# A change to a kernel

A Trainium2 kernel in Tile. Each change is traced through the code before it is run; then its result is given, and at the end why.

## The inputs

From the reference program:

~~~python
D_MODEL = 1024
BATCH = 1
SEQ = 1024
DEPTH = 1
ATT_HEADS = 8
ATT_HEAD_DIM = D_MODEL // ATT_HEADS // 2
ATT_V_DIM = 2 * ATT_HEAD_DIM
ATT_WIDTH = ATT_HEADS * ATT_V_DIM
Q_BLOCK = 128
SSM_WIDTH = D_MODEL // 2
SSM_GROUP = 16
SSM_GROUPS = SSM_WIDTH // SSM_GROUP
SSM_STATE = 64
DT_MIN = 1e-3
DT_MAX = 1e-1
N_BRANCHES = 2
SPLIT_SIZES = [ATT_WIDTH] * 4 + [SSM_WIDTH] * 2 + [D_MODEL] * N_BRANCHES
IN_WIDTH = sum(SPLIT_SIZES)
EPS = 1e-5
kernel_name = 'hybrid_diffattn_s5_gated_block'
_first_inputs = setup_inputs
_narrow_inputs = setup_inputs
~~~

The reference program's inputs, by name, type and shape:

~~~text
x: float32 [1, 1024, 1024]
norm_g: float32 [1, 1024]
w_in: float32 [1, 1024, 7168]
lambda_q1: float32 [1, 64]
lambda_k1: float32 [1, 64]
lambda_q2: float32 [1, 64]
lambda_k2: float32 [1, 64]
subln_g: float32 [1, 128]
w_o_att: float32 [1, 1024, 1024]
ssm_lambda_re: float32 [1, 32, 64]
ssm_lambda_im: float32 [1, 32, 64]
ssm_log_dt: float32 [1, 32]
ssm_b_re: float32 [1, 32, 64, 16]
ssm_b_im: float32 [1, 32, 64, 16]
ssm_c_re: float32 [1, 32, 16, 64]
ssm_c_im: float32 [1, 32, 16, 64]
ssm_d: float32 [1, 32, 16]
w_glu: float32 [1, 512, 512]
b_glu: float32 [1, 512]
w_o_ssm: float32 [1, 512, 1024]
w_out: float32 [1, 1024, 1024]
final_g: float32 [1024]
~~~

## The kernel

This version passes the check below. Parts that the changes do not touch are left out, as marked.

~~~python
import math
from contextlib import ExitStack
import concourse.bass as bass
import concourse.tile as tile
from concourse import mybir
from concourse._compat import with_exitstack
from concourse.masks import make_identity
F32 = mybir.dt.float32
F32R = mybir.dt.float32r
I32 = mybir.dt.int32
AF = mybir.ActivationFunctionType
ALU = mybir.AluOpType
PSUM = bass.MemoryType.PSUM
BIG = 3.0e38
EPS = 1e-5
@with_exitstack
def kernel_body(
    ctx: ExitStack,
    tc: tile.TileContext,
    x: bass.AP,
    norm_g: bass.AP,
    w_in: bass.AP,
# ... lines 23 to 43 left out
):
# ... lines 45 to 47 left out
    D = x.shape[2]
    S = x.shape[1]
    H = 8
    NT = S // 128
    x2 = x[0]
    w_in2 = w_in[0]
    out2 = out[0]
    lambda_init = 0.8 - 0.6 * math.exp(-0.3 * 0)
    def dump(name, ap):
        if name in dbg:
            nc.sync.dma_start(out=dbg[name], in_=ap)
    const = ctx.enter_context(tc.tile_pool(name="const", bufs=1))
    wst = ctx.enter_context(tc.tile_pool(name="wst", bufs=2))
    psP = ctx.enter_context(tc.tile_pool(name="psP", bufs=2, space=PSUM))
    pctx = ExitStack()
    psS = pctx.enter_context(tc.tile_pool(name="psS", bufs=3, space=PSUM))
    psT = pctx.enter_context(tc.tile_pool(name="psT", bufs=2, space=PSUM))
    psO = pctx.enter_context(tc.tile_pool(name="psO", bufs=1, space=PSUM))
    atp = ctx.enter_context(tc.tile_pool(name="atp", bufs=1, side="right"))
    drm = ctx.enter_context(tc.tile_pool(name="drm", bufs=1, space=bass.MemoryType.DRAM))
    def a4(name, shape=(128, S), dt=F32):
        return atp.tile(list(shape), dt, tag="a4", name=name, bufs=8)
    hctx = ExitStack()
    htp = hctx.enter_context(tc.tile_pool(name="htp", bufs=1, side="right"))
    ident = const.tile([128, 128], F32, name="ident")
    make_identity(nc, ident)
    def rsqrt_tiny(pool, dst, m, n, nm):
        t = pool.tile([128, n], F32, tag=f"nt{n}", name=f"nt_{nm}")
        nc.vector.tensor_single_scalar(out=dst.bitcast(I32), in_=m.bitcast(I32), scalar=1, op=ALU.logical_shift_right)
        nc.vector.tensor_scalar(out=dst.bitcast(I32), in0=dst.bitcast(I32), scalar1=-1, scalar2=0x5F3759DF, op0=ALU.mult, op1=ALU.add)
        for _ in range(3):
            nc.vector.tensor_tensor(out=t, in0=dst, in1=dst, op=ALU.mult)
            nc.vector.scalar_tensor_tensor(out=t, in0=t, scalar=-0.5, in1=m, op0=ALU.mult, op1=ALU.mult)
            nc.vector.scalar_tensor_tensor(out=dst, in0=t, scalar=1.5, in1=dst, op0=ALU.add, op1=ALU.mult)
    def exp_exact(pool, dst, src, p, n, nm):
        def tl(k, dt=F32):
            return pool.tile([128, n], dt, tag=f"ex{k}{n}", name=f"ex{k}_{nm}")[:p]
# ... lines 85 to 88 left out
        MAG = 12582912.0
# ... lines 90 to 109 left out
    gcol = const.tile([128, 1], F32, name="gcol")
    nc.sync.dma_start(out=gcol, in_=subln_g.rearrange("o p -> p o"))
    gp = const.tile([128, 1], F32, name="gp")
    nc.vector.tensor_scalar(out=gp, in0=gcol, scalar1=0.5 * (1.0 - lambda_init), scalar2=None, op0=ALU.mult)
    neglam = const.tile([128, 1], F32, name="neglam")
    hTh = htp.tile([128, 8, S], F32R, name="hTh")
    hTl = htp.tile([128, 8, S], F32R, name="hTl")
    with tc.tile_pool(name="xw", bufs=2) as xw:
        xts = []
        for s in range(NT):
            xt = xw.tile([128, D], F32, name="xt", bufs=NT)
            nc.sync.dma_start(out=xt, in_=x2[s * 128:(s + 1) * 128, :])
            xts.append(xt)
        G = xw.tile([128, D], F32, name="G", bufs=1)
        nc.scalar.dma_start(out=G, in_=norm_g[0].partition_broadcast(128))
        for g in range(4):
            ss = xw.tile([128, 2], F32, name="ss")
            for j in range(2):
                xt = xts[2 * g + j]
                sq = xw.tile([128, D], F32, name=f"sq{j}", bufs=1)
# ... lines 130 to 133 left out
            ms = xw.tile([128, 2], F32, name="ms")
            nc.vector.tensor_scalar(out=ms, in0=ss, scalar1=1.0 / D, scalar2=EPS, op0=ALU.mult, op1=ALU.add)
            rs = xw.tile([128, 2], F32, name="rs")
            rsqrt_tiny(xw, rs, ms, 2, f"x{g}")
            for j in range(2):
                s = 2 * g + j
                xn = xw.tile([128, D], F32, name="xn")
                nc.vector.scalar_tensor_tensor(out=xn, in0=xts[s], scalar=rs[:, j:j + 1], in1=G, op0=ALU.mult, op1=ALU.mult)
                sl = slice(s * 128, (s + 1) * 128)
                for q in range(2):
                    kq = slice(4 * q, 4 * q + 4)
                    pt = psS.tile([128, 4, 128], F32, tag="S", name="ptx")
# ... lines 146 to 149 left out
        lt = [xw.tile([128, 64], F32, name=f"lam{i}", bufs=1) for i in range(4)]
        for t, src in zip(lt, (lambda_q1, lambda_k1, lambda_q2, lambda_k2)):
            nc.scalar.dma_start(out=t, in_=src[0].partition_broadcast(128))
        ls = xw.tile([128, 2], F32, name="ls", bufs=1)
# ... lines 154 to 156 left out
        le = xw.tile([128, 2], F32, name="le", bufs=1)
# ... lines 158 to 166 left out
    def raw(k):
        rpools.append(rpools.pop(0))
        return rpools[-1].tile([128, 8, 128], F32, name="wr", bufs=1).rearrange("p k c -> p (k c)").rearrange("p (k c) -> p k c", k=k)
    def wpool():
        wcount[0] += 1
        return wpools[wcount[0] % len(wpools)]
    def load_w(wap, c0, K=8, tiles=None):
        wp = wpool()
        wh, wl = tiles or (wp.tile([128, 8, 128], F32R, name="wh"), wp.tile([128, 8, 128], F32R, name="wl"))
        wh, wl = wh[:, :K], wl[:, :K]
        wr = raw(8)[:, :K]
        nc.sync.dma_start(out=wr, in_=wap[:, c0:c0 + 128].rearrange("(k p) c -> p k c", p=128))
        nc.scalar.activation(out=wh, in_=wr, func=AF.Copy)
        nc.gpsimd.tensor_tensor(out=wl, in0=wr, in1=wh.bitcast(F32), op=ALU.subtract)
        return wh, wl
    def proj(w, rh, rl, half, K=8):
        wh, wl = w
        ps = psP.tile([128, 512], F32, tag="P", name="pp")
        sl = slice(half * 512, (half + 1) * 512)
        for k in range(K):
            nc.tensor.matmul(ps, wh[:, k, :], rh[:, k, sl], start=(k == 0), stop=False)
            nc.tensor.matmul(ps, wh[:, k, :], rl[:, k, sl], start=False, stop=False)
            nc.tensor.matmul(ps, wl[:, k, :], rh[:, k, sl], start=False, stop=(k == K - 1))
        return ps
    v = nc.vector
    gp_ = nc.gpsimd
    def tt(eng, o, a, b, op):
        eng.tensor_tensor(out=o, in0=a, in1=b, op=op)
    scr = [None, 1024]
    def st(shape):
        n = math.prod(shape)
        if scr[1] + n > 1024:
            scr[:] = [a4("scr"), 0]
        a = scr[0][:, scr[1]:scr[1] + n]
        scr[1] += n
        if len(shape) == 2:
            a = a.rearrange("p (a b) -> p a b", b=shape[1])
        return a
    class Scratch:
        def tile(self, shape, dt, tag=None, name=None):
            a = st(shape[1:])
            return a if dt == F32 else a.bitcast(dt)
    SG = const.tile([128, 1], F32, name="SG")
    v.memset(SG[0:64], 1.0)
    v.memset(SG[64:128], -1.0)
    PR = const.tile([128, 32, 9], F32, name="PR")
    PI = const.tile([128, 32, 9], F32, name="PI")
    r8 = const.tile([128, 32], F32, name="r8")
    cr = const.tile([128, 32], F32, name="cr")
    ci = const.tile([128, 32], F32, name="ci")
    FC = const.tile([128, 32, 16], F32, name="FC")
    FS = const.tile([128, 32, 16], F32, name="FS")
    GC = const.tile([128, 32, 8], F32, name="GC")
    GS = const.tile([128, 32, 8], F32, name="GS")
    def s5_params():
        lre, lim = st([32]), st([32])
        for dst, src in ((lre, ssm_lambda_re), (lim, ssm_lambda_im)):
# ... lines 224 to 226 left out
            pt = psT.tile([128, 4, 128], F32, tag="T", name="ptl")
# ... lines 228 to 239 left out
        MAG = 12582912.0
        C1, C2 = 6.28125, 0.0019340515136718750
        C3 = 2.0 * math.pi - C1 - C2
        IT = 1.0 / (2.0 * math.pi)
# ... lines 244 to 249 left out
        A, AL, NN = st([8, 32]), st([8, 32]), st([8, 32])
# ... lines 251 to 262 left out
        HS, HC, SN = st([8, 32]), st([8, 32]), st([8, 32])
        sc = [(-1) ** k / math.factorial(2 * k + 1) for k in range(8)]
        cc = [(-1) ** k / math.factorial(2 * k) for k in range(8)]
        for dst, co in ((HS, sc), (HC, cc)):
# ... lines 267 to 272 left out
        CO = HC
# ... lines 274 to 278 left out
        for C, Sn, k0, steps in ((FC, FS, 1, 4), (GC, GS, 5, 3)):
# ... lines 280 to 305 left out
        for _ in range(2):
# ... lines 307 to 323 left out
    aD = drm.tile([H, 128, S], F32, name="aD")
    with ExitStack() as hs:
        hp = hs.enter_context(tc.tile_pool(name="hp", bufs=1))
        tn = hs.enter_context(tc.tile_pool(name="tn", bufs=3))
        E = hp.tile([128, S], F32, name="E")
        nc.gpsimd.iota(E, pattern=[[-1, S]], base=S - 128, channel_multiplier=1, allow_small_or_imprecise_dtypes=True)
        nc.vector.tensor_scalar(out=E, in0=E, scalar1=0.5, scalar2=None, op0=ALU.mult)
        nc.gpsimd.affine_select(out=E, in_=E, pattern=[[-1, S]], base=S - 128, channel_multiplier=1, compare_op=ALU.is_ge, fill=BIG)
        QL = hp.tile([128, S], F32R, name="QL")
        lo, hi = slice(0, 64), slice(64, 128)
        def d4(name, shape=(128, S), dt=F32):
            return hp.tile(list(shape), dt, tag="d4", name=name, bufs=4)
        hd = [dict() for _ in range(H + 1)]
        def hs_(b):
            return slice(b * 512, (b + 1) * 512)
        def z_half(h, b):
            d = hd[h]
            if b == 0:
                d["wz"] = load_w(w_in2, 3072 + h * 128)
                d["sz"] = hp.tile([128, S], F32, name="sz")
            sl, sz = hs_(b), d["sz"]
            ps = proj(d["wz"], hTh, hTl, b)
            nc.scalar.activation(out=sz[:, sl], in_=ps, func=AF.Tanh, scale=0.5)
            nc.vector.scalar_tensor_tensor(out=sz[:, sl], in0=sz[:, sl], scalar=1.0, in1=ps, op0=ALU.add, op1=ALU.mult)
        def v_half(h, b, tiles=None):
            d = hd[h]
            if b == 0:
                d["wv"] = load_w(w_in2, 2048 + h * 128, tiles=tiles)
                d["vT"] = hp.tile([128, S], F32, name="vT")
            nc.scalar.activation(out=d["vT"][:, hs_(b)], in_=proj(d["wv"], hTh, hTl, b), func=AF.Copy)
        def v_tr(h):
            d = hd[h]
            d["vh"] = hp.tile([128, 8, 128], F32R, name="vh")
            d["vl"] = hp.tile([128, 8, 128], F32R, name="vl")
            for b in range(2):
                pt = psT.tile([128, 4, 128], F32, tag="T", name="ptv")
                for j in range(4):
                    nc.tensor.transpose(pt[:, j, :], d["vT"][:, (4 * b + j) * 128:(4 * b + j + 1) * 128], ident)
                s4 = slice(4 * b, 4 * b + 4)
                nc.scalar.activation(out=d["vh"][:, s4, :], in_=pt, func=AF.Copy)
                nc.vector.tensor_tensor(out=d["vl"][:, s4, :], in0=pt, in1=d["vh"][:, s4, :].bitcast(F32), op=ALU.subtract)
        def k_half(h, b):
            d = hd[h]
            if b == 0:
                d["wk"] = load_w(w_in2, 1024 + h * 128)
                d["K0"] = hp.tile([128, S], F32R, name="K0", bufs=2)
                d["K1"] = hp.tile([128, S], F32R, name="K1", bufs=2)
            sl, K0, K1 = hs_(b), d["K0"], d["K1"]
            ps = proj(d["wk"], hTh, hTl, b)
            nc.scalar.activation(out=K0[lo, sl], in_=ps[lo], func=AF.Copy)
            nc.scalar.activation(out=K1[hi, sl], in_=ps[hi], func=AF.Copy)
            nc.vector.tensor_tensor(out=K0[hi, sl], in0=ps[lo], in1=K0[lo, sl].bitcast(F32), op=ALU.subtract)
            nc.vector.tensor_tensor(out=K1[lo, sl], in0=ps[hi], in1=K1[hi, sl].bitcast(F32), op=ALU.subtract)
        def q_half(h, b):
            d = hd[h]
            if b == 0:
                d["wq"] = load_w(w_in2, h * 128)
                d["Q0"] = hp.tile([128, S], F32R, name="QH0")
                d["Q1"] = hp.tile([128, S], F32R, name="QH1")
            sl, Q0, Q1 = hs_(b), d["Q0"], d["Q1"]
            ps = proj(d["wq"], hTh, hTl, b)
            nc.scalar.activation(out=Q0[lo, sl], in_=ps[lo], func=AF.Copy, scale=-0.125)
            nc.sync.dma_start(out=Q0[hi, sl].bitcast(F32), in_=Q0[lo, sl].bitcast(F32))
            nc.scalar.activation(out=Q1[hi, sl], in_=ps[hi], func=AF.Copy, scale=-0.125)
            nc.sync.dma_start(out=Q1[lo, sl].bitcast(F32), in_=Q1[hi, sl].bitcast(F32))
            nc.vector.scalar_tensor_tensor(out=QL[lo, sl], in0=ps[lo], scalar=-0.125, in1=Q0[lo, sl].bitcast(F32), op0=ALU.mult, op1=ALU.subtract)
            nc.vector.scalar_tensor_tensor(out=QL[hi, sl], in0=ps[hi], scalar=-0.125, in1=Q1[hi, sl].bitcast(F32), op0=ALU.mult, op1=ALU.subtract)
        def stage_a(h, i):
            d = hd[h]
            K = (i + 1) * 128
            qs = slice(i * 128, (i + 1) * 128)
            if i % 4 == 0:
                d["zz"] = d.get("zz", []) + [tn.tile([128, 4], F32, name="zz4")]
            P, Z = [], []
            for c, (QH, KK, hv) in enumerate(((d["Q0"], d["K0"], lo), (d["Q1"], d["K1"], hi))):
                t = hp.tile([128, S], F32, name=f"t{c}", bufs=2 - c)
                mns = []
                for k0 in range(0, K, 512):
                    k1 = min(K, k0 + 512)
                    ps = psS.tile([128, 512], F32, tag="S", name="ps")[:, 0:k1 - k0]
                    nc.tensor.matmul(ps, QH[:, qs], KK[:, k0:k1], start=True, stop=False)
                    nc.tensor.matmul(ps, QL[hv, qs], KK[hv, k0:k1], start=False, stop=True)
                    mn = tn.tile([128, 1], F32, name=f"mn{c}")
                    nc.vector.tensor_tensor_reduce(out=t[:, k0:k1], in0=ps, in1=E[:, S - K + k0:S - K + k1], op0=ALU.add, op1=ALU.min,
                                                   scale=1.0, scalar=mns[0] if mns else BIG, accum_out=mn)
                    mns.append(mn)
                mn = mns[-1]
                z = d["zz"][i // 4][:, i % 4:i % 4 + 1] if c == 0 else tn.tile([128, 1], F32, name="z1")
                nc.scalar.activation(out=t[:, :K], in_=t[:, :K], func=AF.Exp, scale=-1.0, bias=mn, accum_out=z)
                P.append(t)
                Z.append(z)
            rz = tn.tile([128, 1], F32, name="rz")
            nc.vector.reciprocal(out=rz, in_=Z[1])
            cf = tn.tile([128, 1], F32, name="cf")
            nc.vector.scalar_tensor_tensor(out=cf, in0=Z[0], scalar=neglam, in1=rz, op0=ALU.mult, op1=ALU.mult)
            nc.vector.scalar_tensor_tensor(out=P[0][:, :K], in0=P[1][:, :K], scalar=cf, in1=P[0][:, :K], op0=ALU.mult, op1=ALU.add)
            d["pd", i] = P[0]
        def stage_b(h, i):
            d = hd[h]
            pd = d.pop(("pd", i))
            if i % 2 == 0:
                al = d4 if i % 4 == 0 else a4
                d["dT"] = [tuple(al(n, (128, 4, 2, 128), F32R) for n in ("dTh", "dTl")) for b in range(1 + i // 4)]
            for b in range((i + 4) // 4):
                n = min(4, i + 1 - 4 * b)
                pt = psT.tile([128, 4, 128], F32, tag="T", name="ptd")
                for k in range(n):
                    kk = 4 * b + k
                    nc.tensor.transpose(pt[:, k, :], pd[:, kk * 128:(kk + 1) * 128], ident)
                dTh, dTl = (t[:, 0:n, i % 2, :] for t in d["dT"][b])
                nc.scalar.activation(out=dTh, in_=pt[:, :n, :], func=AF.Copy)
                nc.vector.tensor_tensor(out=dTl, in0=pt[:, :n, :], in1=dTh.bitcast(F32), op=ALU.subtract)
            if i % 2 == 1:
                p = i // 2
                if p % 2 == 0:
                    d["po"] = psO.tile([128, 4, 128], F32, tag="O", name="po")
                po = d["po"]
                c0 = 2 * (p % 2)
                for kk in range(i + 1):
                    j0 = 0 if kk < i else 1
                    dTh, dTl = (t[:, kk % 4, j0:2, :] for t in d["dT"][kk // 4])
                    o = po[:, c0 + j0:c0 + 2, :]
                    nc.tensor.matmul(o, d["vh"][:, kk, :], dTh, start=(kk == 0), stop=False)
                    nc.tensor.matmul(o, d["vl"][:, kk, :], dTh, start=False, stop=False)
                    nc.tensor.matmul(o, d["vh"][:, kk, :], dTl, start=False, stop=(kk == i))
        def stage_o(h, g):
            d = hd[h]
            zz4 = d["zz"][g]
            os_ = hp.tile([128, 4, 128], F32, name="os")
            nc.scalar.activation(out=os_, in_=d["po"], func=AF.Copy)
            pt = psT.tile([128, 4, 128], F32, tag="T", name="pto")
            for j in range(4):
                nc.tensor.transpose(pt[:, j, :], os_[:, j, :], ident)
            ss4 = tn.tile([128, 4], F32, name="ss4")
            for j in range(4):
                nc.scalar.activation(out=os_[:, j, :], in_=pt[:, j, :], func=AF.Square, accum_out=ss4[:, j:j + 1])
            m4 = tn.tile([128, 4], F32, name="m4")
            nc.vector.scalar_tensor_tensor(out=m4, in0=zz4, scalar=EPS, in1=zz4, op0=ALU.mult, op1=ALU.mult)
            nc.vector.scalar_tensor_tensor(out=m4, in0=ss4, scalar=1.0 / 128, in1=m4, op0=ALU.mult, op1=ALU.add)
            r4 = tn.tile([128, 4], F32, name="r4")
            rsqrt_tiny(tn, r4, m4, 4, f"o{h}{g}")
            on = hp.tile([128, 4, 128], F32, name="on")
            for j in range(4):
                nc.vector.tensor_scalar(out=on[:, j, :], in0=pt[:, j, :], scalar1=r4[:, j:j + 1], scalar2=None, op0=ALU.mult)
            pt = psT.tile([128, 4, 128], F32, tag="T", name="ptn")
            for j in range(4):
                nc.tensor.transpose(pt[:, j, :], on[:, j, :], ident)
            sl = hs_(g)
            if g == 0:
                d["aT"] = a4("aT")
            nc.vector.scalar_tensor_tensor(out=d["aT"][:, sl], in0=pt.rearrange("p a b -> p (a b)"), scalar=gp, in1=d["sz"][:, sl],
                                           op0=ALU.mult, op1=ALU.mult)
            nc.sync.dma_start(out=aD[h, :, sl], in_=d["aT"][:, sl])
        pre = [d4(n, (128, 8, 128), F32R) for n in ("dTh", "dTl")]
        k_half(0, 0)
        q_half(0, 0)
        v_half(0, 0, pre)
        k_half(0, 1)
        q_half(0, 1)
        v_half(0, 1)
        v_tr(0)
        for h in range(H):
            if h > 0:
                nc.vector.tensor_scalar(out=E, in0=E, scalar1=0.5, scalar2=None, op0=ALU.mult)
            fill = [lambda h=h, b=b: z_half(h, b) for b in range(2)]
            late = []
            if h + 1 < H:
                fill += [lambda h=h, b=b: v_half(h + 1, b) for b in range(2)]
                fill += [lambda h=h, b=b: k_half(h + 1, b) for b in range(2)]
                late = [lambda h=h, b=b: q_half(h + 1, b) for b in range(2)]
            for i in range(8):
                stage_a(h, i)
                if fill:
                    fill.pop(0)()
                if i == 7 and late:
                    late.pop(0)()
                if i >= 1:
                    stage_b(h, i - 1)
                if i == 4:
                    stage_o(h, 0)
            if late:
                late.pop(0)()
            stage_b(h, 7)
            stage_o(h, 1)
            if h + 1 < H:
                v_tr(h + 1)
    pctx.close()
    mctx = ExitStack()
    mp = mctx.enter_context(tc.tile_pool(name="mp", bufs=1))
    def m4(name, shape=(128, S), dt=F32):
        return mp.tile(list(shape), dt, tag="m4", name=name, bufs=4)
    def u4(name, shape=(128, S), dt=F32):
        return mp.tile(list(shape), dt, tag="u4", name=name, bufs=3)
    sctx = ExitStack()
    sp = sctx.enter_context(tc.tile_pool(name="sp", bufs=1))
    ps5 = sctx.enter_context(tc.tile_pool(name="ps5", bufs=1, space=PSUM))
    btags = {"ptc": "W", "ptW": "W", "pk": "K", "ptU": "U", "px": "X", "py": "Y", "pty": "Y"}
    def bank(name):
        if name == "ptu":
            return psP.tile([128, 4, 128], F32, tag="P", name=name)
        return ps5.tile([128, 4, 128], F32, tag=btags[name], name=name, bufs=2 if btags[name] == "Y" else 1)
    def s4(tag, bufs, shape=(128, S), name=None):
        return sp.tile(list(shape), F32, tag=tag, name=name or tag, bufs=bufs)
    def m2(tag, bufs, shape=(128, 4, 128), name=None):
        return sp.tile(list(shape), F32, tag=tag, name=name or tag, bufs=bufs)
    def bc16(a):
        return a.unsqueeze(2).to_broadcast([128, 32, 16])
    ga = []
    def ga_unit(m, al):
        wg = load_w(w_in2, 5120 + m * 128)
        t = al("ga")
        for b in range(2):
            sl = slice(b * 512, (b + 1) * 512)
            nc.scalar.activation(out=t[:, sl], in_=proj(wg, hTh, hTl, b), func=AF.Tanh, scale=0.5)
        ga.append(t)
    def u_unit(b):
        wu = load_w(w_in2, 4096 + b * 128)
        uT = u4("uT")
        for hf in range(2):
            nc.scalar.activation(out=uT[:, hf * 512:(hf + 1) * 512], in_=proj(wu, hTh, hTl, hf), func=AF.Copy)
        uv = uT.rearrange("p (c j) -> p j c", j=8)
        U = u4("U", (128, 8, 128))
        for q in range(2):
            pt = bank("ptu").rearrange("p a b -> p (a b)").rearrange("p (g j h) -> p g j h", g=8, j=4)
            for j in range(4):
                nc.tensor.transpose(pt[:, :, j, :], uv[:, 7 - (4 * q + j), :], ident)
            nc.scalar.activation(out=U[:, :, 64 * q:64 * q + 64], in_=pt.rearrange("p g j h -> p g (j h)"), func=AF.Copy)
        return U
    U = u_unit(0)
    BSX = s4("y1", 1, (128, 2, 32, 16), "BSX")
# ... lines 554 to 561 left out
    BB = s4("BB", 1, (128, 2, 32, 16))
# ... lines 563 to 567 left out
    dT = const.tile([128, 32], F32, tag="cr", name="dT")[0:16]
    nc.scalar.dma_start(out=dT, in_=ssm_d[0].rearrange("g h -> h g"))
    CT = s4("CT", 1, (128, 2, 32, 16))
# ... lines 571 to 574 left out
        pt = bank("ptc")
# ... lines 576 to 579 left out
    NTO = 2
    Toeps = [sp.tile([128, 4, 128], F32, name=f"Toep{i}") for i in range(NTO)]
# ... lines 582 to 587 left out
    def stage_p(i):
        d = sb[i]
        g0 = 4 * i
        gs = slice(g0, g0 + 4)
        def pw(a, o, n):
            return a[:, gs, o:o + n].unsqueeze(3).to_broadcast([128, 4, n, 16])
        def cb(a, n):
            return a[:, gs, :].unsqueeze(2).to_broadcast([128, 4, n, 16])
        W = m2("W", 2, (128, 4, 8, 16))
        tmp = m2("tw", 1, (128, 4, 8, 16))
        tt(v, W, cb(BB[:, 0], 8), pw(PR, 0, 8), ALU.mult)
        tt(gp_, tmp, cb(BB[:, 1], 8), pw(PI, 0, 8), ALU.mult)
        tt(v, W, W, tmp, ALU.add)
        pt = bank("ptW")
        for g in range(4):
            nc.tensor.transpose(pt[:, g, :], W[:, g].rearrange("p j h -> p (j h)"), ident)
        Win = m2("Win", 1)
        nc.scalar.activation(out=Win, in_=pt, func=AF.Copy)
        CA = sp.tile([128, 4, 9, 16], F32, name="CA", bufs=2)
        tmp = m2("tc", 1, (128, 4, 8, 16))
        v.tensor_copy(out=CA[:, :, 0, :], in_=CT[:, 0, gs, :])
        tt(v, CA[:, :, 1:9], cb(CT[:, 0], 8), pw(PR, 1, 8), ALU.mult)
        tt(v, tmp, cb(CT[:, 1], 8), pw(PI, 1, 8), ALU.mult)
        tt(v, CA[:, :, 1:9], CA[:, :, 1:9], tmp, ALU.add)
        pk = bank("pk")
        for g in range(4):
            nc.tensor.matmul(pk[0:16, g, :], BB[:, 0, g0 + g, :], CA[:, g, 0:8, :].rearrange("p t h -> p (t h)"), start=True, stop=True)
        Kt = m2("W", 2, name="Kt")[0:16]
        nc.scalar.activation(out=Kt, in_=pk[0:16], func=AF.Copy)
        Dd = m2("tc", 1, (128, 4, 128), name="Dd")[0:16, :, 0:16]
        tt(v, Dd, dT[:, gs].unsqueeze(2).to_broadcast([16, 4, 16]), ident[0:16, 0:16].unsqueeze(1).to_broadcast([16, 4, 16]), ALU.mult)
        tt(v, Kt[:, :, 0:16], Kt[:, :, 0:16], Dd, ALU.add)
        Toep = Toeps[i % NTO]
        for j in range(8):
            nc.sync.dma_start(out=Toep[16 * (7 - j):16 * (8 - j), :, 16 * j:128], in_=Kt[:, :, 0:128 - 16 * j])
        COS = m2("COS", 2, (128, 4, 8, 16))
        SIN = m2("SIN", 2, (128, 4, 8, 16))
        tcs = m2("tc", 1, (128, 4, 8, 16))
        tsn = m2("tw", 1, (128, 4, 8, 16), "tsn")
        def fine(a):
            return a[:, gs, :].unsqueeze(2).to_broadcast([128, 4, 8, 16])
        def coarse(a):
            return a[:, gs, :].unsqueeze(3).to_broadcast([128, 4, 8, 16])
        tt(v, COS, coarse(GC), fine(FC), ALU.mult)
        tt(v, tcs, coarse(GS), fine(FS), ALU.mult)
        tt(v, COS, COS, tcs, ALU.subtract)
        tt(gp_, SIN, coarse(GS), fine(FC), ALU.mult)
        tt(gp_, tsn, coarse(GC), fine(FS), ALU.mult)
        tt(gp_, SIN, SIN, tsn, ALU.add)
        COS, SIN = (t.rearrange("p g a b -> p g (a b)") for t in (COS, SIN))
        d.update(Win=Win, CA=CA, Toep=Toep, COS=COS, SIN=SIN)
    def stage_x(i):
        d = sb[i]
        g0 = 4 * i
        U, COS, SIN = Us[i // 2], d["COS"], d["SIN"]
        pt = bank("ptU")
        for g in range(4):
            nc.tensor.transpose(pt[:, g, :], U[:, 4 * (i % 2) + g, :], ident)
        UT = m2("UT", 2)
# ... lines 647 to 655 left out
        XP = m2("XP", 2)
# ... lines 657 to 669 left out
    def stage_y(i):
        d = sb[i]
        b, q = divmod(i, 2)
        UT, V, CA, Toep = d["UT"], d["V"], d["CA"], d["Toep"]
        if q == 0:
            y1s[b] = s4("y1", 1, (128, 8, 128))
        y1 = y1s[b]
        py = bank("py").rearrange("p a b -> p (a b)").rearrange("p (l g h) -> p l g h", l=8, g=4)
        for g in range(4):
            nc.tensor.matmul(py[:, :, g, :], UT[:, g, :], Toep[:, g, :], start=True, stop=False)
            nc.tensor.matmul(py[:, :, g, :], V[:, g, :], CA[:, g, 1:9, :].rearrange("p t h -> p (t h)"), start=False, stop=True)
        pyf = py.rearrange("p l g h -> p l (g h)")
        yq = y1[:, :, 64 * q:64 * q + 64]
        nc.scalar.activation(out=yq, in_=pyf, func=AF.Square, scale=math.sqrt(0.044715))
        v.scalar_tensor_tensor(out=yq, in0=yq, scalar=1.0, in1=pyf, op0=ALU.add, op1=ALU.mult)
        nc.scalar.activation(out=yq, in_=yq, func=AF.Tanh, scale=math.sqrt(2.0 / math.pi))
        v.scalar_tensor_tensor(out=yq, in0=yq, scalar=1.0, in1=pyf, op0=ALU.add, op1=ALU.mult)
        if q == 1:
            y = m4("yT")
            for r in range(2):
                pt = bank("pty")
                for l in range(4):
                    nc.tensor.transpose(pt[:, l, :], y1[:, 4 * r + l, :], ident)
                nc.scalar.activation(out=y.rearrange("p (c l) -> p l c", l=8)[:, 4 * r:4 * r + 4, :], in_=pt, func=AF.Copy, scale=0.5)
            yT[b] = y
    stage_p(0)
    for i in range(8):
# ... lines 697 to 703 left out
        ga_unit(i, a4)
    stage_y(7)
    sm = []
    def zs_unit(m, al):
        wz = load_w(w_in2, 4608 + m * 128)
        t = al("sm")
        for b in range(2):
            sl = slice(b * 512, (b + 1) * 512)
            ps = proj(wz, hTh, hTl, b)
            nc.scalar.activation(out=t[:, sl], in_=ps, func=AF.Tanh, scale=0.5)
            v.scalar_tensor_tensor(out=t[:, sl], in0=t[:, sl], scalar=1.0, in1=ps, op0=ALU.add, op1=ALU.mult)
        sm.append(t)
# ... lines 716 to 718 left out
    ps1 = ctx.enter_context(tc.tile_pool(name="ps1", bufs=6, space=PSUM))
    def bank(name):
        return ps1.tile([128, 4, 128], F32, tag="B", name=name)
    xp = mctx.enter_context(tc.tile_pool(name="xp", bufs=1))
    def x4(name, shape=(128, S), dt=F32):
        return xp.tile(list(shape), dt, tag="x4", name=name, bufs=NX)
    NX = 12
    def hl(pairs):
        class R:
            def __getitem__(self, idx):
                return pairs[idx[1]][:, idx[2]]
        return R()
    def split(src, nm, scale, al):
        th = al[0](nm + "h", dt=F32R)
        tl = al[1](nm + "l", dt=F32R)
        nc.scalar.activation(out=th, in_=src, func=AF.Copy, scale=scale)
        if scale == 1.0:
            gp_.tensor_tensor(out=tl, in0=src, in1=th.bitcast(F32), op=ALU.subtract)
        else:
            v.scalar_tensor_tensor(out=tl, in0=src, scalar=scale, in1=th.bitcast(F32), op0=ALU.mult, op1=ALU.subtract)
        return th, tl
    def load_w4(wap, c0):
        wp = wpool()
        t = [wp.tile([128, 8, 128], F32R, name=n).rearrange("p k c -> p (k c)").rearrange("p (k c) -> p k c", k=4) for n in ("wh", "wl")]
        wr = raw(4)
        nc.sync.dma_start(out=wr, in_=wap[:, c0:c0 + 256].rearrange("(k p) c -> p k c", p=128))
        nc.scalar.activation(out=t[0], in_=wr, func=AF.Copy)
        gp_.tensor_tensor(out=t[1], in0=wr, in1=t[0].bitcast(F32), op=ALU.subtract)
        return [tuple(a[:, :, q * 128:(q + 1) * 128] for a in t) for q in range(2)]
    wst2 = mctx.enter_context(tc.tile_pool(name="wst2", bufs=1))
    rpools.append(wst2)
    bgl = const.tile([128, 4], F32, name="bgl")
# ... lines 751 to 782 left out
    ap = actx.enter_context(tc.tile_pool(name="ap", bufs=1, side="right"))
    aT = []
# ... lines 785 to 789 left out
    for h in range(8):
        aH = ap.tile([128, S], F32R, name="aH", bufs=8)
        aL = ap.tile([128, S], F32R, name="aL", bufs=8)
# ... lines 793 to 800 left out
    MA = [x4, x4, m4, x4, m4, x4, u4, x4]
    wo_a = [a4, a4, a4, a4, a4, a4, a4, a4]
    w_out2 = w_out[0]
    def load_wo(q, n, al):
        th, tl = (f(nm, (128, 2, 512), F32R) for f, nm in zip(al, ("woh", "wol")))
        wr = raw(2)
        nc.sync.dma_start(out=wr, in_=w_out2[256 * q:256 * q + 256, n * 512:(n + 1) * 512].rearrange("(k p) c -> p k c", p=128))
        nc.scalar.activation(out=th, in_=wr, func=AF.Copy)
        gp_.tensor_tensor(out=tl, in0=wr, in1=th.bitcast(F32), op=ALU.subtract)
        return th, tl
# ... lines 811 to 825 left out
    fp = ctx.enter_context(tc.tile_pool(name="fp", bufs=1, side="right"))
# ... lines 827 to 829 left out
    for s in range(NT):
        t = fp.tile([128, D], F32, name="xr", bufs=NT)
        nc.scalar.dma_start(out=t, in_=x2[s * 128:(s + 1) * 128, :])
        xr.append(t)
    def f4(name, shape, dt):
        return fp.tile(list(shape), dt, tag="f4", name=name, bufs=8)
    for q in range(4):
        wo1.append(load_wo(q, 1, (f4, f4)))
    for n, wo in enumerate((wo0, wo1)):
        for s in range(NT):
# ... lines 840 to 848 left out
            if n == 1:
                ss = fp.tile([128, 1], F32, name="fss", bufs=2)
# ... lines 851 to 853 left out
                rs = fp.tile([128, 1], F32, name="frs", bufs=2)
# ... lines 855 to 858 left out
_INS = ["x", "norm_g", "w_in", "lambda_q1", "lambda_k1", "lambda_q2", "lambda_k2", "subln_g", "w_o_att",
        "ssm_lambda_re", "ssm_lambda_im", "ssm_log_dt", "ssm_b_re", "ssm_b_im", "ssm_c_re", "ssm_c_im",
        "ssm_d", "w_glu", "b_glu", "w_o_ssm", "w_out", "final_g"]
_OUTS = [((1, 1024, 1024), "float32")]
def kernel(**inputs):
# ... lines 864 to 870 left out
    for name in _INS:
        a = _np.ascontiguousarray(inputs[name])
        arrays[f"in_{name}_dram"] = a
        args.append(nc.dram_tensor(f"in_{name}_dram", a.shape, _mybir.dt.from_np(a.dtype), kind="ExternalInput").ap())
    for i, (shape, dtype) in enumerate(_OUTS):
        dt = _mybir.dt.from_np(_np.dtype(dtype))
        args.append(nc.dram_tensor(f"out_{i}_dram", shape, dt, kind="ExternalOutput").ap())
# ... lines 878 to 881 left out
_INS = ["x", "norm_g", "w_in", "lambda_q1", "lambda_k1", "lambda_q2", "lambda_k2", "subln_g", "w_o_att",
        "ssm_lambda_re", "ssm_lambda_im", "ssm_log_dt", "ssm_b_re", "ssm_b_im", "ssm_c_re", "ssm_c_im",
        "ssm_d", "w_glu", "b_glu", "w_o_ssm", "w_out", "final_g"]
_OUTS = [((1, 1024, 1024), "float32")]
~~~

## The check

Each version is built for the chip and then run in the instruction-level simulator with its race detector on. The run must end, and the outputs must be finite and agree with the reference within bounds. A version can fail by a data race, a semaphore race, a deadlock, NaN or inf, wrong values, a read of memory that it has not written, or a refusal by the build. The simulator fills memory that was never written with NaN and refuses most reads of bytes that still belong to an earlier tile. Tile gives a tile its slot at its first write; tiles of one tag take their slots in the order in which the code first writes them, while other ready work may be reordered; a deadlock over slots is found when the kernel is built.

## Change 1, to the kernel above

~~~diff
--- before.py
+++ after.py
@@ -71,11 +71,17 @@
     htp = hctx.enter_context(tc.tile_pool(name="htp", bufs=1, side="right"))
     ident = const.tile([128, 128], F32, name="ident")
     make_identity(nc, ident)
-    def rsqrt_tiny(pool, dst, m, n, nm):
+    def rsqrt_tiny(pool, dst, m, n, nm, e=None):
         t = pool.tile([128, n], F32, tag=f"nt{n}", name=f"nt_{nm}")
         nc.vector.tensor_single_scalar(out=dst.bitcast(I32), in_=m.bitcast(I32), scalar=1, op=ALU.logical_shift_right)
         nc.vector.tensor_scalar(out=dst.bitcast(I32), in0=dst.bitcast(I32), scalar1=-1, scalar2=0x5F3759DF, op0=ALU.mult, op1=ALU.add)
         for _ in range(3):
+            if e is not None:
+                e.tensor_tensor(out=t, in0=dst, in1=dst, op=ALU.mult)
+                e.tensor_tensor(out=t, in0=t, in1=m, op=ALU.mult)
+                e.tensor_scalar(out=t, in0=t, scalar1=-0.5, scalar2=1.5, op0=ALU.mult, op1=ALU.add)
+                e.tensor_tensor(out=dst, in0=t, in1=dst, op=ALU.mult)
+                continue
             nc.vector.tensor_tensor(out=t, in0=dst, in1=dst, op=ALU.mult)
             nc.vector.scalar_tensor_tensor(out=t, in0=t, scalar=-0.5, in1=m, op0=ALU.mult, op1=ALU.mult)
             nc.vector.scalar_tensor_tensor(out=dst, in0=t, scalar=1.5, in1=dst, op0=ALU.add, op1=ALU.mult)
@@ -190,6 +196,43 @@
         return ps
     v = nc.vector
     gp_ = nc.gpsimd
+    class Fill:
+        def __init__(self):
+            self.units = []
+            self.gen = None
+        def add(self, load, halves):
+            u = [load, halves, None]
+            self.units.append(u)
+        def _load(self, j):
+            if j < len(self.units) and self.units[j][2] is None:
+                self.units[j][2] = self.units[j][0]()
+        def _run(self):
+            j = 0
+            while True:
+                while j >= len(self.units):
+                    yield False
+                self._load(j)
+                _, halves, w = self.units[j]
+                for n, (b, done) in enumerate(halves):
+                    if n == len(halves) - 1:
+                        self._load(j + 1)
+                    ps = psP.tile([128, 512], F32, tag="P", name="pp")
+                    wh, wl = w
+                    sl = slice(b * 512, (b + 1) * 512)
+                    for k in range(8):
+                        for q, (a, r) in enumerate(((wh, hTh), (wh, hTl), (wl, hTh))):
+                            nc.tensor.matmul(ps, a[:, k, :], r[:, k, sl], start=(k == 0 and q == 0), stop=(k == 7 and q == 2))
+                            if k == 7 and q == 2:
+                                done(ps)
+                            yield True
+                j += 1
+        def __call__(self, n):
+            if self.gen is None:
+                self.gen = self._run()
+            for _ in range(n):
+                if not next(self.gen):
+                    return
+    F = Fill()
     def tt(eng, o, a, b, op):
         eng.tensor_tensor(out=o, in0=a, in1=b, op=op)
     scr = [None, 1024]
@@ -323,11 +366,11 @@
     s5_params()
     aD = drm.tile([H, 128, S], F32, name="aD")
     with ExitStack() as hs:
+        hs.enter_context(tc.manual_schedule(engines={mybir.EngineType.PE}))
         hp = hs.enter_context(tc.tile_pool(name="hp", bufs=1))
         tn = hs.enter_context(tc.tile_pool(name="tn", bufs=3))
         E = hp.tile([128, S], F32, name="E")
         nc.gpsimd.iota(E, pattern=[[-1, S]], base=S - 128, channel_multiplier=1, allow_small_or_imprecise_dtypes=True)
-        nc.vector.tensor_scalar(out=E, in0=E, scalar1=0.5, scalar2=None, op0=ALU.mult)
         nc.gpsimd.affine_select(out=E, in_=E, pattern=[[-1, S]], base=S - 128, channel_multiplier=1, compare_op=ALU.is_ge, fill=BIG)
         QL = hp.tile([128, S], F32R, name="QL")
         lo, hi = slice(0, 64), slice(64, 128)
@@ -336,82 +379,87 @@
         hd = [dict() for _ in range(H + 1)]
         def hs_(b):
             return slice(b * 512, (b + 1) * 512)
-        def z_half(h, b):
+        def z_unit(h):
+            d = hd[h]
+            def done(b, ps):
+                if b == 0:
+                    d["sz"] = hp.tile([128, S], F32, name="sz")
+                sl, sz = hs_(b), d["sz"]
+                nc.scalar.activation(out=sz[:, sl], in_=ps, func=AF.Tanh, scale=0.5)
+                nc.vector.scalar_tensor_tensor(out=sz[:, sl], in0=sz[:, sl], scalar=1.0, in1=ps, op0=ALU.add, op1=ALU.mult)
+            unit(3072 + h * 128, done)
+        def v_unit(h, **kw):
+            d = hd[h]
+            def done(b, ps):
+                if b == 0:
+                    d["vT"] = hp.tile([128, S], F32, name="vT")
+                nc.scalar.activation(out=d["vT"][:, hs_(b)], in_=ps, func=AF.Copy)
+            unit(2048 + h * 128, done, **kw)
+        def unit(c0, done, halves=(0, 1), load=None):
+            F.add(load or (lambda: load_w(w_in2, c0)), [(b, lambda ps, b=b: done(b, ps)) for b in halves])
+        def v_tr(h, b):
             d = hd[h]
             if b == 0:
-                d["wz"] = load_w(w_in2, 3072 + h * 128)
-                d["sz"] = hp.tile([128, S], F32, name="sz")
-            sl, sz = hs_(b), d["sz"]
-            ps = proj(d["wz"], hTh, hTl, b)
-            nc.scalar.activation(out=sz[:, sl], in_=ps, func=AF.Tanh, scale=0.5)
-            nc.vector.scalar_tensor_tensor(out=sz[:, sl], in0=sz[:, sl], scalar=1.0, in1=ps, op0=ALU.add, op1=ALU.mult)
-        def v_half(h, b, tiles=None):
-            d = hd[h]
-            if b == 0:
-                d["wv"] = load_w(w_in2, 2048 + h * 128, tiles=tiles)
-                d["vT"] = hp.tile([128, S], F32, name="vT")
-            nc.scalar.activation(out=d["vT"][:, hs_(b)], in_=proj(d["wv"], hTh, hTl, b), func=AF.Copy)
-        def v_tr(h):
-            d = hd[h]
-            d["vh"] = hp.tile([128, 8, 128], F32R, name="vh")
-            d["vl"] = hp.tile([128, 8, 128], F32R, name="vl")
-            for b in range(2):
+                d["vh"] = hp.tile([128, 8, 128], F32R, name="vh")
+                d["vl"] = hp.tile([128, 8, 128], F32R, name="vl")
+            if True:
                 pt = psT.tile([128, 4, 128], F32, tag="T", name="ptv")
                 for j in range(4):
                     nc.tensor.transpose(pt[:, j, :], d["vT"][:, (4 * b + j) * 128:(4 * b + j + 1) * 128], ident)
                 s4 = slice(4 * b, 4 * b + 4)
                 nc.scalar.activation(out=d["vh"][:, s4, :], in_=pt, func=AF.Copy)
                 nc.vector.tensor_tensor(out=d["vl"][:, s4, :], in0=pt, in1=d["vh"][:, s4, :].bitcast(F32), op=ALU.subtract)
-        def k_half(h, b):
-            d = hd[h]
-            if b == 0:
-                d["wk"] = load_w(w_in2, 1024 + h * 128)
-                d["K0"] = hp.tile([128, S], F32R, name="K0", bufs=2)
-                d["K1"] = hp.tile([128, S], F32R, name="K1", bufs=2)
-            sl, K0, K1 = hs_(b), d["K0"], d["K1"]
-            ps = proj(d["wk"], hTh, hTl, b)
-            nc.scalar.activation(out=K0[lo, sl], in_=ps[lo], func=AF.Copy)
-            nc.scalar.activation(out=K1[hi, sl], in_=ps[hi], func=AF.Copy)
-            nc.vector.tensor_tensor(out=K0[hi, sl], in0=ps[lo], in1=K0[lo, sl].bitcast(F32), op=ALU.subtract)
-            nc.vector.tensor_tensor(out=K1[lo, sl], in0=ps[hi], in1=K1[hi, sl].bitcast(F32), op=ALU.subtract)
-        def q_half(h, b):
-            d = hd[h]
-            if b == 0:
-                d["wq"] = load_w(w_in2, h * 128)
-                d["Q0"] = hp.tile([128, S], F32R, name="QH0")
-                d["Q1"] = hp.tile([128, S], F32R, name="QH1")
-            sl, Q0, Q1 = hs_(b), d["Q0"], d["Q1"]
-            ps = proj(d["wq"], hTh, hTl, b)
-            nc.scalar.activation(out=Q0[lo, sl], in_=ps[lo], func=AF.Copy, scale=-0.125)
-            nc.sync.dma_start(out=Q0[hi, sl].bitcast(F32), in_=Q0[lo, sl].bitcast(F32))
-            nc.scalar.activation(out=Q1[hi, sl], in_=ps[hi], func=AF.Copy, scale=-0.125)
-            nc.sync.dma_start(out=Q1[lo, sl].bitcast(F32), in_=Q1[hi, sl].bitcast(F32))
-            nc.vector.scalar_tensor_tensor(out=QL[lo, sl], in0=ps[lo], scalar=-0.125, in1=Q0[lo, sl].bitcast(F32), op0=ALU.mult, op1=ALU.subtract)
-            nc.vector.scalar_tensor_tensor(out=QL[hi, sl], in0=ps[hi], scalar=-0.125, in1=Q1[hi, sl].bitcast(F32), op0=ALU.mult, op1=ALU.subtract)
-        def stage_a(h, i):
+        def k_unit(h, **kw):
+            d = hd[h]
+            def done(b, ps):
+                if b == 0:
+                    d["K0"] = hp.tile([128, S], F32R, name="K0", bufs=2)
+                    d["K1"] = hp.tile([128, S], F32R, name="K1", bufs=2)
+                sl, K0, K1 = hs_(b), d["K0"], d["K1"]
+                nc.scalar.activation(out=K0[lo, sl], in_=ps[lo], func=AF.Copy)
+                nc.scalar.activation(out=K1[hi, sl], in_=ps[hi], func=AF.Copy)
+                nc.vector.tensor_tensor(out=K0[hi, sl], in0=ps[lo], in1=K0[lo, sl].bitcast(F32), op=ALU.subtract)
+                nc.vector.tensor_tensor(out=K1[lo, sl], in0=ps[hi], in1=K1[hi, sl].bitcast(F32), op=ALU.subtract)
+            unit(1024 + h * 128, done, **kw)
+        def q_unit(h, **kw):
+            d = hd[h]
+            def done(b, ps):
+                if b == 0:
+                    d["Q0"] = hp.tile([128, S], F32R, name="QH0")
+                    d["Q1"] = hp.tile([128, S], F32R, name="QH1")
+                sl, Q0, Q1 = hs_(b), d["Q0"], d["Q1"]
+                nc.scalar.activation(out=Q0[lo, sl], in_=ps[lo], func=AF.Copy, scale=-0.125 * 2 ** (h + 1))
+                nc.sync.dma_start(out=Q0[hi, sl].bitcast(F32), in_=Q0[lo, sl].bitcast(F32))
+                nc.scalar.activation(out=Q1[hi, sl], in_=ps[hi], func=AF.Copy, scale=-0.125 * 2 ** (h + 1))
+                nc.sync.dma_start(out=Q1[lo, sl].bitcast(F32), in_=Q1[hi, sl].bitcast(F32))
+                nc.vector.scalar_tensor_tensor(out=QL[lo, sl], in0=ps[lo], scalar=-0.125 * 2 ** (h + 1), in1=Q0[lo, sl].bitcast(F32), op0=ALU.mult, op1=ALU.subtract)
+                nc.vector.scalar_tensor_tensor(out=QL[hi, sl], in0=ps[hi], scalar=-0.125 * 2 ** (h + 1), in1=Q1[hi, sl].bitcast(F32), op0=ALU.mult, op1=ALU.subtract)
+            unit(h * 128, done, **kw)
+        def stage_a(h, i, c):
             d = hd[h]
             K = (i + 1) * 128
             qs = slice(i * 128, (i + 1) * 128)
-            if i % 4 == 0:
+            if i % 4 == 0 and c == 0:
                 d["zz"] = d.get("zz", []) + [tn.tile([128, 4], F32, name="zz4")]
-            P, Z = [], []
-            for c, (QH, KK, hv) in enumerate(((d["Q0"], d["K0"], lo), (d["Q1"], d["K1"], hi))):
-                t = hp.tile([128, S], F32, name=f"t{c}", bufs=2 - c)
-                mns = []
-                for k0 in range(0, K, 512):
-                    k1 = min(K, k0 + 512)
-                    ps = psS.tile([128, 512], F32, tag="S", name="ps")[:, 0:k1 - k0]
-                    nc.tensor.matmul(ps, QH[:, qs], KK[:, k0:k1], start=True, stop=False)
-                    nc.tensor.matmul(ps, QL[hv, qs], KK[hv, k0:k1], start=False, stop=True)
-                    mn = tn.tile([128, 1], F32, name=f"mn{c}")
-                    nc.vector.tensor_tensor_reduce(out=t[:, k0:k1], in0=ps, in1=E[:, S - K + k0:S - K + k1], op0=ALU.add, op1=ALU.min,
-                                                   scale=1.0, scalar=mns[0] if mns else BIG, accum_out=mn)
-                    mns.append(mn)
-                mn = mns[-1]
-                z = d["zz"][i // 4][:, i % 4:i % 4 + 1] if c == 0 else tn.tile([128, 1], F32, name="z1")
-                nc.scalar.activation(out=t[:, :K], in_=t[:, :K], func=AF.Exp, scale=-1.0, bias=mn, accum_out=z)
-                P.append(t)
-                Z.append(z)
+            QH, KK, hv = ((d["Q0"], d["K0"], lo), (d["Q1"], d["K1"], hi))[c]
+            t = hp.tile([128, S], F32, name=f"t{c}", bufs=2 - c)
+            mns = []
+            for k0 in range(0, K, 512):
+                k1 = min(K, k0 + 512)
+                ps = psS.tile([128, 512], F32, tag="S", name="ps")[:, 0:k1 - k0]
+                nc.tensor.matmul(ps, QH[:, qs], KK[:, k0:k1], start=True, stop=False)
+                nc.tensor.matmul(ps, QL[hv, qs], KK[hv, k0:k1], start=False, stop=True)
+                mn = tn.tile([128, 1], F32, name=f"mn{c}")
+                nc.vector.tensor_tensor_reduce(out=t[:, k0:k1], in0=ps, in1=E[:, S - K + k0:S - K + k1], op0=ALU.add, op1=ALU.min,
+                                               scale=0.5 ** (h + 1), scalar=mns[0] if mns else BIG, accum_out=mn)
+                mns.append(mn)
+            mn = mns[-1]
+            z = d["zz"][i // 4][:, i % 4:i % 4 + 1] if c == 0 else tn.tile([128, 1], F32, name="z1")
+            nc.scalar.activation(out=t[:, :K], in_=t[:, :K], func=AF.Exp, scale=-1.0, bias=mn, accum_out=z)
+            if c == 0:
+                d["a", i] = t, z
+                return
+            P, Z = zip(d.pop(("a", i)), (t, z))
             rz = tn.tile([128, 1], F32, name="rz")
             nc.vector.reciprocal(out=rz, in_=Z[1])
             cf = tn.tile([128, 1], F32, name="cf")
@@ -433,6 +481,8 @@
                 dTh, dTl = (t[:, 0:n, i % 2, :] for t in d["dT"][b])
                 nc.scalar.activation(out=dTh, in_=pt[:, :n, :], func=AF.Copy)
                 nc.vector.tensor_tensor(out=dTl, in0=pt[:, :n, :], in1=dTh.bitcast(F32), op=ALU.subtract)
+        def stage_v(h, i):
+            d = hd[h]
             if i % 2 == 1:
                 p = i // 2
                 if p % 2 == 0:
@@ -448,12 +498,18 @@
                     nc.tensor.matmul(o, d["vh"][:, kk, :], dTl, start=False, stop=(kk == i))
         def stage_o(h, g):
             d = hd[h]
-            zz4 = d["zz"][g]
             os_ = hp.tile([128, 4, 128], F32, name="os")
             nc.scalar.activation(out=os_, in_=d["po"], func=AF.Copy)
+            d["os"] = os_
+        def stage_o1(h, g):
+            d = hd[h]
+            zz4 = d["zz"][g]
+            os_ = d["os"]
             pt = psT.tile([128, 4, 128], F32, tag="T", name="pto")
             for j in range(4):
                 nc.tensor.transpose(pt[:, j, :], os_[:, j, :], ident)
+            on = hp.tile([128, 4, 128], F32, name="on")
+            nc.scalar.activation(out=on, in_=pt, func=AF.Copy)
             ss4 = tn.tile([128, 4], F32, name="ss4")
             for j in range(4):
                 nc.scalar.activation(out=os_[:, j, :], in_=pt[:, j, :], func=AF.Square, accum_out=ss4[:, j:j + 1])
@@ -461,10 +517,13 @@
             nc.vector.scalar_tensor_tensor(out=m4, in0=zz4, scalar=EPS, in1=zz4, op0=ALU.mult, op1=ALU.mult)
             nc.vector.scalar_tensor_tensor(out=m4, in0=ss4, scalar=1.0 / 128, in1=m4, op0=ALU.mult, op1=ALU.add)
             r4 = tn.tile([128, 4], F32, name="r4")
-            rsqrt_tiny(tn, r4, m4, 4, f"o{h}{g}")
-            on = hp.tile([128, 4, 128], F32, name="on")
+            rsqrt_tiny(tn, r4, m4, 4, f"o{h}{g}", nc.gpsimd)
             for j in range(4):
-                nc.vector.tensor_scalar(out=on[:, j, :], in0=pt[:, j, :], scalar1=r4[:, j:j + 1], scalar2=None, op0=ALU.mult)
+                nc.gpsimd.tensor_scalar(out=on[:, j, :], in0=on[:, j, :], scalar1=r4[:, j:j + 1], scalar2=None, op0=ALU.mult)
+            d["on"] = on
+        def stage_o3(h, g):
+            d = hd[h]
+            on = d["on"]
             pt = psT.tile([128, 4, 128], F32, tag="T", name="ptn")
             for j in range(4):
                 nc.tensor.transpose(pt[:, j, :], on[:, j, :], ident)
@@ -475,38 +534,58 @@
                                            op0=ALU.mult, op1=ALU.mult)
             nc.sync.dma_start(out=aD[h, :, sl], in_=d["aT"][:, sl])
         pre = [d4(n, (128, 8, 128), F32R) for n in ("dTh", "dTl")]
-        k_half(0, 0)
-        q_half(0, 0)
-        v_half(0, 0, pre)
-        k_half(0, 1)
-        q_half(0, 1)
-        v_half(0, 1)
-        v_tr(0)
+        w0 = {}
+        def first(n, fn, c0, tiles=None):
+            def load():
+                if n not in w0:
+                    w0[n] = load_w(w_in2, c0, tiles=tiles)
+                return w0[n]
+            return load
+        l0 = [(k_unit, first("k", k_unit, 1024)), (q_unit, first("q", q_unit, 0)), (v_unit, first("v", v_unit, 2048, pre))]
+        for b in range(2):
+            for fn, load in l0:
+                fn(0, halves=(b,), load=load)
         for h in range(H):
-            if h > 0:
-                nc.vector.tensor_scalar(out=E, in0=E, scalar1=0.5, scalar2=None, op0=ALU.mult)
-            fill = [lambda h=h, b=b: z_half(h, b) for b in range(2)]
-            late = []
             if h + 1 < H:
-                fill += [lambda h=h, b=b: v_half(h + 1, b) for b in range(2)]
-                fill += [lambda h=h, b=b: k_half(h + 1, b) for b in range(2)]
-                late = [lambda h=h, b=b: q_half(h + 1, b) for b in range(2)]
-            for i in range(8):
-                stage_a(h, i)
-                if fill:
-                    fill.pop(0)()
-                if i == 7 and late:
-                    late.pop(0)()
-                if i >= 1:
-                    stage_b(h, i - 1)
-                if i == 4:
-                    stage_o(h, 0)
-            if late:
-                late.pop(0)()
-            stage_b(h, 7)
-            stage_o(h, 1)
+                v_unit(h + 1)
+            z_unit(h)
             if h + 1 < H:
-                v_tr(h + 1)
+                k_unit(h + 1)
+                q_unit(h + 1)
+        F(144)
+        v_tr(0, 0)
+        v_tr(0, 1)
+        F(6)
+        NF = 6
+        for t in range(8 * H + 4):
+            h, i = divmod(t, 8)
+            h1, i1 = divmod(t - 1, 8)
+            if t < 8 * H:
+                stage_a(h, i, 0)
+            F(NF)
+            if t < 8 * H:
+                stage_a(h, i, 1)
+            F(NF)
+            if 1 <= t <= 8 * H:
+                stage_b(h1, i1)
+            F(NF)
+            if i == 1 and 0 < h < H:
+                v_tr(h, 0)
+            if i == 1 and h > 0:
+                stage_o1(h - 1, 1)
+            if i == 5:
+                stage_o1(h, 0)
+            if i == 7:
+                stage_o3(h, 0)
+            if i == 3 and h > 0:
+                stage_o3(h - 1, 1)
+            F(NF)
+            if i == 1 and 0 < h < H:
+                v_tr(h, 1)
+            if 1 <= t <= 8 * H:
+                stage_v(h1, i1)
+                if i1 in (3, 7):
+                    stage_o(h1, i1 // 4)
     pctx.close()
     mctx = ExitStack()
     mp = mctx.enter_context(tc.tile_pool(name="mp", bufs=1))
~~~

### Trace

1. Hunks, in order.
 - `rsqrt_tiny` gains `e`; the Newton steps may run on another engine, over tags `nt4`, `r4`, `m4`.
 - `Fill` emits projections one matmul at a time, using `psP` tag "P" (two banks).
 - `hs.enter_context(tc.manual_schedule(engines={mybir.EngineType.PE}))` holds TensorE to code order; E loses its halving.
 - Units z, v, k, q replace the half functions (tags `sz`, `vT`, `K0`, `K1`, `QH0`, `QH1`, the single tile `QL`); `v_tr` splits by b.
 - `stage_a` splits by c and scales by `0.5 ** (h + 1)`; `stage_v` splits from `stage_b`; `stage_o` becomes three parts, with `on` scaled on GpSimd.
 - A new loop over t has four `F(NF)` calls, NF = 6.

2. Newton on GpSimd. t = -0.5*dst*dst*m + 1.5, then dst = t*dst, as before. Operands `r4`, `m4`, `t` are SBUF tiles, and `on` is first copied out of PSUM by ScalarE. The Trainium skill's rule that GpSimd has no PSUM access is met.

3. E scaling. Q carries -0.125 * 2**(h+1), so (ps*2^(h+1) + E)*0.5^(h+1) = ps + E*0.5^(h+1). At h = 0 that is E/2, and at h = 7 E/256, matching the repeated halvings. BIG plus a score stays below the fp32 maximum, and 3e38/256 still drives the exponential to zero. Closed, if `scale` multiplies the op0 result.

4. Count of fill matmuls. One half is 8*3 = 24. The first six single-half units take 144, equal to `F(144)`, so k, q, v of head 0 are complete before `v_tr(0, 0)`. Afterwards head h has v(h+1), z(h), k(h+1), q(h+1), 48 each, 192 in all; eight values of t at 24 give 192. With the leading `F(6)`, the offset at the start of (h, i) is 6 + 24*i. Head 7 has only z. Supply exceeds need, and `yield False` ends it.

5. QL, one tile for all heads. q(h+1) half 0 finishes at offset 168: i = 6 starts at 150 and its third F reaches 168. Could it overwrite QL columns still needed? Half 0 is columns 0:512, read only for i = 0..3. Half 1 finishes at 192, the third F of i = 7, after both parts of `stage_a(h, 7)`. Readers precede writers in code, so dependencies order them correctly.

6. Q0/Q1, one slot each. The new Q at i = 6 must wait for `stage_a(h, 7)`. Meanwhile its P bank stays held, q half 1 takes the other bank, and the next user of the held bank is matmul 193, in the fourth F of i = 7. Both `stage_a(h, 7)` calls are earlier on TensorE, so no cycle.

7. `sz`, one slot. z(h+1) half 0 finishes at 72, in i = 2; it waits for `stage_o3(h, 1)` at i = 3. Half 1 ends at 96, the third F of i = 3. Matmul 97, which needs the bank of half 0, comes in the fourth F, after the `stage_o3` transposes. Closed by one call. Head 7 has no P matmul after z, so nothing stalls TensorE there.

8. `vT`, one slot (`hp` has bufs=1 and the name is unchanged). Take head 1.
 - vT(1) was written in head 0; its last readers are the transposes of `v_tr(1, 1)`.
 - v(2) half 0 is matmuls 1-24. i = 0 starts at 6 and reaches 12, 18, 24, 30; at 24 `done(0, ps)` emits the ScalarE copy into the new vT(2).
 - v(2) half 1 is matmuls 25-48; i = 1 reaches 36, 42, 48.
 - The code then places `v_tr(h, 0)`, next `F(NF)`, and only then `v_tr(h, 1)`.

9. Does that fourth F need something that `v_tr(1, 1)` frees? Its matmuls are 49-54, the start of z(1) half 0, with a new `psP.tile(..., tag="P")`. The two P banks hold v(2) half 0 and half 1. The first is released once ScalarE copies it into vT(2). That copy is the first write of vT(2), and needs the single slot held by vT(1). vT(1) is released when all its accesses are done, including the transposes of columns 512:1024 in `v_tr(1, 1)`.

10. Can order save it? On TensorE, `manual_schedule` names PE, so matmul 49 stays before `v_tr(1, 1)`. The Trainium skill also states that matmuls start and complete in program order. ScalarE may be reordered, but no other work supplies a vT slot. The chain is matmul 49 -> P bank -> copy to vT(2) -> vT slot -> `v_tr(1, 1)` -> matmul 49 in TensorE order. This is a closed cycle. Head 0 escapes because both `v_tr(0, b)` calls precede the loop; head 1 is the first to meet it.

11. Remaining slots, briefly. K has two slots, and the one reused belongs to a head whose `stage_a` is finished. `a4` takes pair, quad, aT per head, seven tiles, so aT(h) can outlive into i = 3 of the next head within eight slots. `vh`/`vl` are rewritten at i = 1, after `stage_v(h-1, 7)` at i = 0. `po` is copied by `stage_o` before the next group starts. The contents of `wpools` are left out and are not needed for the finding.

12. Weighing. Values and QL ordering hold, and Q and `sz` slots resolve just in time. The vT cycle involves only printed tags with two P banks and one vT slot, and holds on every schedule that keeps TensorE in code order. The slot allocation cannot progress, so the build should report a deadlock at head 1, before any simulated output.

Verdict before the run: it deadlocks (chance of passing: 7 in 100).

### Result

The version deadlocked.

~~~text
DeadlockException: Deadlock detected!
Tile dT_6405 (needed by I-6406, InstDMACopy from kernel.py::648) is waiting for a slot of tag 'cr' of pool 'const' (bufs=1); all of that tag's slots are held by cr_377.
Tile vT_1518 (needed by I-1519, InstActivation from kernel.py::396) is waiting for a slot of tag 'vT' (without tag= or offset=, a tile's tag is its name) of pool 'hp' (bufs=1); all of that tag's slots are held by vT_893.
Tile pp_1648 (needed by I-1649, InstMatmult from kernel.py::224) is waiting for a slot of tag 'P' of pool 'psP' (bufs=2); all of that tag's slots are held by pp_1458, pp_1526.
Tile wr_2058 (needed by I-2059, InstDMACopy from kernel.py::184) is waiting for a slot of tag 'wr' (without tag= or offset=, a tile's tag is its name) of pool 'wst' (bufs=1); all of that tag's slots are held by wr_1854.
Tile wh_1852 (needed by I-1856, InstActivation from kernel.py::185) is waiting for a slot of tag 'wh' (without tag= or offset=, a tile's tag is its name) of pool 'wst' (bufs=2); all of that tag's slots are held by wh_1520, wh_1708.
If the tiles on a line above must be live at the same time, raise bufs= for their tag or give some of them another tag.
  line 957, in kernel: with _tile.TileContext(nc) as tc:
~~~

## Trying a fix

Steps 9 and 10 found this fault. vT_1518 lacks the slot of vT_893, and pp_1648 waits on pp_1458 and pp_1526 in tag P. A repair must put `v_tr(h, 1)` before the fourth `F(NF)`; moving it costs no memory.

~~~diff
--- before.py
+++ after.py
@@ -572,4 +572,5 @@
             if i == 1 and 0 < h < H:
                 v_tr(h, 0)
+                v_tr(h, 1)
             if i == 1 and h > 0:
                 stage_o1(h - 1, 1)
@@ -581,6 +582,4 @@
                 stage_o3(h - 1, 1)
             F(NF)
-            if i == 1 and 0 < h < H:
-                v_tr(h, 1)
             if 1 <= t <= 8 * H:
                 stage_v(h1, i1)
~~~

All readers of the old vT now precede matmul 49 on TensorE, so the copy of v(h+1) half 0 gets its slot and frees the P bank. The new order asks psT for ptv, ptv, pto in a row; the two ptv tiles drain into vh and vl, whose old readers ended at i = 0. The sz and Q slots still close before their fourth calls. The remaining risk is a numerical or left-out-line fault that the deadlock hid. Chance of passing: 85 in 100.

The patched version passed the check.

The run confirms that the moved call closes the deadlock; the patched version was not run on a chip. The patch cures the fault and gives up the six fill matmuls that stood between the two transpose groups. The try says a repair "must put `v_tr(h, 1)` before the fourth `F(NF)`": it need not. A second `vT` slot would also break the cycle, if SBUF space were freed for it.

## Why change 1 failed

The rule that decides is Tile's: a slot frees only after the old tile's last access, and the message, which names only holders and waiters, fits it. Before the change the whole `v_tr(h + 1)` was written ahead of the next `v_half`, and nothing held TensorE to code order there. The `wh` and `wr` lines are likely weight loads queued behind, and `dT_6405` later work.

On a chip. The build stops while the instructions are being ordered, so no program exists and nothing reaches a chip.

The trace in hindsight. The trace's forecast was right, with the right cause. Steps 8 to 10 decided it. Step 4 has false words. It says "Supply exceeds need": after the first 144 matmuls the units supply 7*192 + 48 = 1392, while the calls ask for 6 + 68*24 = 1638, so the queue runs dry and `yield False` answers. The finding does not use it. Step 3 closed on an assumption, that `scale` multiplies the `op0` result; the patched version leaves those lines alone, so its pass likely supports it. Step 9's release rule is consistent with the message.

To carry over. When projection matmuls are interleaved one by one under a fixed TensorE order, check each tile whose new writer must free a PSUM bank. All TensorE work that the release of its reused slot waits for, directly or through another engine, must be written before the matmul that needs that bank. A tag with one slot meets this soonest; more slots move the old tile further back, which can break the cycle, as a second `vT` slot would here.
